# A change to a kernel

A Trainium2 kernel in raw Bass. Each change is traced through the code before it is run; then its result is given, and at the end why.

## The inputs

From the reference program:

~~~python
D_MODEL = 1024
BATCH = 1
SEQ = 256
DEPTH = 1
RET_HEADS = 4
RET_HEAD_DIM = D_MODEL // 2 // RET_HEADS
RET_WIDTH = RET_HEADS * RET_HEAD_DIM
RET_CHUNK = 128
DN_HEADS = 4
DN_HEAD_DIM = D_MODEL // 2 // DN_HEADS
DN_WIDTH = DN_HEADS * DN_HEAD_DIM
DN_CHUNK = 64
CONV_WIDTH = 4
ROPE_THETA = 10000.0
N_GROUPS = 4
EXPERTS_PER_GROUP = 8
N_EXPERTS = N_GROUPS * EXPERTS_PER_GROUP
TOP_K = 2
D_EXPERT = D_MODEL // 2
N_MOD = 6
NORM_EPS = 1e-6
IN_COLS = 4 * RET_WIDTH + 4 * DN_WIDTH + 2 * DN_HEADS
N_MIXERS = 4
EPS = 1e-6
POOL_WINDOWS = (2, 4, 8, 16)
POOL_GROUP = D_MODEL // len(POOL_WINDOWS)
S5_GROUP = 16
S5_GROUPS = D_MODEL // S5_GROUP
S5_STATE = 64
S5_DT_MIN = 1e-3
S5_DT_MAX = 1e-1
LRU_WIDTH = D_MODEL
LRU_BLOCKS = 4
LRU_BLOCK = LRU_WIDTH // LRU_BLOCKS
LRU_CONV = 4
LRU_C = 8.0
SB_HEADS = 16
SB_HEAD_DIM = D_MODEL // SB_HEADS
SB_Q_BLOCK = 128
FFN_HIDDEN = 2816
FFN_CONV = 3
_drawn_inputs = setup_inputs
def setup_inputs(seed=0):
    out = dict(first_inputs(seed))
    for name, value in second_inputs(seed + 1).items():
        if name != "x":
            out[name + "_2"] = value
    return out
def setup_inputs(seed=0):
    import zlib
    import numpy as np
    out = dict(_drawn_inputs(seed))
    spreads = {}
    factors = {'norm1_w': 3.449,
     'dn_norm_w': 4.595,
     'norm2_w': 3.37,
     'b_group': 23.52,
     'b_expert': 4.678,
     'final_norm_w': 102.77,
     'norm_mix_g_2': 74.585,
     'norm_ffn_g_2': 17.694,
     'pool_b_2': 123.33,
     'ffn_conv_b_2': 34.54}
    for name, (base, spread) in spreads.items():
        noise = np.random.default_rng([zlib.crc32(name.encode()), seed]).standard_normal(out[name].shape)
        drawn = base * np.exp(spread * noise) if base else spread * noise
        out[name] = __import__('jax').numpy.asarray(drawn.astype(out[name].dtype))
    for name, factor in factors.items():
        out[name] = (out[name] * factor).astype(out[name].dtype)
    return out
~~~

## The kernel

This version passes the check below. Parts that the changes do not touch are left out, as marked.

~~~python
from contextlib import ExitStack
import numpy as np
import concourse.bass as bass
from concourse import mybir
ALU = mybir.AluOpType
ACT = mybir.ActivationFunctionType
AX = mybir.AxisListType.X
F32 = mybir.dt.float32
F32R = mybir.dt.float32r
I32 = mybir.dt.int32
U32 = mybir.dt.uint32
R = 4
# ... lines 13 to 23 left out
class Lane:
    def __init__(self, sem):
        self.sem, self.n, self.ops = sem, 0, []
    def do(self, fn, *deps, inc=True):
        if inc:
            self.n += 1
        self.ops.append((fn, tokens(deps), (self.sem, 1) if inc else None))
        return (self.sem, self.n)
    def after(self, fn, *deps):
        return self.do(fn, (self.sem, self.n), *deps)
    def dma(self, fn, flag, *deps):
        flag[1] += 16
        self.ops.append((fn, tokens(deps), (flag[0], 16)))
        return (flag[0], flag[1])
    def wait(self, *deps):
        self.ops.append((None, tokens(deps), None))
    def play(self, eng, seen=None):
        seen = {} if seen is None else seen
        for fn, deps, up in self.ops:
            for sem, val in deps:
                if val > seen.get(sem.name, 0):
                    eng.wait_ge(sem, val)
                    seen[sem.name] = val
# ... lines 47 to 92 left out
def layout():
    at, out = 0, {}
    for k, v in constants().items():
        out[k] = (at, v.shape[1])
        at += v.shape[1]
    return out, at
def program(nc, I, out):
    where, n_const = layout()
    ctx = ExitStack()
    with ctx:
        def sb(name, shape, dt=F32):
            return ctx.enter_context(nc.sbuf_tensor(name, shape, dt))
        def sem(name):
# ... lines 106 to 108 left out
        ring = sb("ring", [128, R, 4096])
        X = sb("X", [128, 2, 1024])
        gates = sb("gates", [128, 2, 1024])
        MX = sb("MX", [128, 2, 1024])
        S = sb("S", [128, 3250])
# ... lines 114 to 117 left out
        def sa(name, shape):
            return room_a.enter_context(nc.sbuf_tensor(name, shape, F32))
# ... lines 120 to 122 left out
        hT = sa("hT", [128, 8, 256])
# ... lines 124 to 128 left out
        g2x = hT[:, 0:2, :].rearrange("p a b -> p (a b)")
# ... lines 130 to 137 left out
        ident, incl, strict, ones = cst("ident"), cst("incl"), cst("strict"), cst("ones")
        eps = cst("eps")
        s_at = [0]
        def small(n):
            a = s_at[0]
            s_at[0] += n
            assert s_at[0] <= 3250
            return S[:, a:a + n]
        pe, ve, ac, po, sp = (Lane(sem(n)) for n in ("pe_n", "ve_n", "ac_n", "po_n", "sp_n"))
        def flag(name):
            return [sem(name), 0]
        def both(a, b):
            return (a, b)
        free = [None] * 8
        turn = [0]
        kept = set()
        def bank():
            while turn[0] % 8 in kept:
                turn[0] += 1
            b = turn[0] % 8
            turn[0] += 1
# ... lines 159 to 165 stand in the diff
        def unit(src, cols, inner, *deps):
            s = rota[at_slot[0] % len(rota)]
            at_slot[0] += 1
# ... lines 169 to 176 stand in the diff
        t_e = load(f_e, C[:, :], I["consts"][:, 0:258])
        load(f_st, stacks[48:56, 0, :], I["c"].rearrange("l (m p) -> (l m) p", p=128))
        load(f_st, stacks[0:48, 0, :], I["conv_w"].rearrange("l k (m p) -> (l k m) p", p=128))
        load(f_st, stacks[56:104, 0, :], I["b_ada"].rearrange("l (m p) -> (l m) p", p=128))
        load(f_st, stacks[104:112, 0, :], I["norm1_w"].rearrange("l (m p) -> (l m) p", p=128))
        t_st = load(f_st, stacks[112:120, 0, :], I["norm2_w"].rearrange("l (m p) -> (l m) p", p=128))
        t_xl = load(f_x, X[:, :, :], I["x"].rearrange("b (n p) d -> p (b n) d", p=128))
        t_c = load(f_c, CB[:, :], I["consts"][:, 258:n_const])
        dnw, alog, dtb, rb = small(128), small(4), small(4), small(36)
        by_row = small(24).rearrange("p (a c) -> p a c", a=3)
        load(f_v, AB[:, :, :], I["w_in"][0, :, 4096:4104].rearrange("(c p) n -> p c n", p=128))
        load(f_v, dnw, I["dn_norm_w"][0, :].partition_broadcast(128))
        load(f_v, alog, I["a_log"][0, :].partition_broadcast(128))
        load(f_v, dtb, I["dt_bias"][0, :].partition_broadcast(128))
        ac.dma(lambda e: e.dma_start(posi[:, :], I["positions"].rearrange("b (n p) -> p (b n)", p=128),
                                     allow_slow_non_contiguous=True), f_v)
        load(f_v, gates[:, 0, :], I["b_ada"][0, 2048:3072].partition_broadcast(128))
        load(f_v, gates[:, 1, :], I["b_ada"][0, 5120:6144].partition_broadcast(128))
        load(f_v, by_row[:, 0, :], I["b_ada"][0, 3072:4096].rearrange("(p c) -> p c", c=8))
        load(f_v, by_row[:, 1, :], I["b_ada"][0, 4096:5120].rearrange("(p c) -> p c", c=8))
        load(f_v, by_row[:, 2, :], I["norm2_w"][0, :].rearrange("(p c) -> p c", c=8))
        load(f_v, WR[:, :, 0:4], I["w_group"][0].rearrange("(c p) n -> p c n", p=128))
        load(f_v, WR[:, :, 4:36], I["w_expert"][0].rearrange("(c p) n -> p c n", p=128))
        load(f_v, rb[:, 0:4], I["b_group"][0, :].partition_broadcast(128))
        load(f_v, rb[:, 4:36], I["b_expert"][0, :].partition_broadcast(128))
        cw2 = I["ffn_conv_w_2"].rearrange("l k (m p) -> (l k m) p", p=128)
        load(f_v, stacks[0:96, 1, :], cw2[0:96, :])
        load(f_v, stacks[0:36, 2, :], cw2[96:132, :])
        load(f_v, stacks[36:80, 2, :], I["ffn_conv_b_2"].rearrange("l (m p) -> (l m) p", p=128))
        load(f_v, stacks[80:88, 2, :], I["norm_mix_g_2"].rearrange("l (m p) -> (l m) p", p=128))
        t_v = load(f_v, stacks[88:96, 2, :], I["norm_ffn_g_2"].rearrange("l (m p) -> (l m) p", p=128))
        half = cst("nhalf")
        def rsqrt(dst, src, scale, eps_val, tmp, *deps):
            m, y, t = tmp
            k = half.to_broadcast([128, src.shape[1]])
            po.after(lambda e: e.tensor_scalar(m, src, scale, eps_val, ALU.mult, ALU.add), *deps)
            t1 = po.after(lambda e: e.tensor_tensor(y, m, k, ALU.pow), t_c)
            ve.after(lambda e: e.tensor_tensor(t, y, y, ALU.mult), t1)
            ve.after(lambda e: e.tensor_tensor(t, t, m, ALU.mult))
            ve.after(lambda e: e.tensor_scalar(t, t, -0.5, 1.5, ALU.mult, ALU.add))
            return ve.after(lambda e: e.tensor_tensor(dst, y, t, ALU.mult))
        ss, rr = small(16), small(16)
        tms = [[small(8) for _ in range(3)] for _ in range(2)]
        def row_norm(n, src, junk, *deps):
            t = ac.after(lambda e: e.activation(junk, src, ACT.Square, accum_out=ss[:, n:n + 1]), *deps)
            return rsqrt(rr[:, n:n + 1], ss[:, n:n + 1], 1.0 / 1024, 1e-6, [q[:, 0:1] for q in tms[n]], t)
        def turn_rows(dst, src, n, scale, shift, *deps):
            toks = []
            for g in range(2):
                b, ps, fr = bank()
                for c in range(4):
                    t = pe.do(lambda e, ps=ps, c=c, g=g: e.transpose(
                        ps[:, c * 128:(c + 1) * 128], src[:, (4 * g + c) * 128:(4 * g + c + 1) * 128], ident),
                        fr, *deps, inc=(c == 3))
                d = dst[:, 4 * g:4 * g + 4, n * 128:(n + 1) * 128]
                q = ps[:, :].rearrange("p (c t) -> p c t", c=4)
                if scale is None:
                    if g:
                        t = ve.do(lambda e, d=d, q=q: e.tensor_copy(d, q), t)
                    else:
                        t = ac.do(lambda e, d=d, q=q: e.copy(d, q), t)
                    free[b] = t
                    toks.append(t)
                    continue
                for c in range(4):
# ... lines 242 to 247 left out
                    elif g == 0:
                        u = ac.do(lambda e, d=d, q=q, c=c, m=m: e.activation(d[:, c, :], q[:, c, :], ACT.Identity,
                                                         scale=scale[:, m:m + 1], bias=shift[:, m:m + 1]), t)
# ... lines 251 to 256 left out
        def tokens_by(acts, w, t_w, col, width, ps, fr, deps, chunks=8):
# ... lines 258 to 281 left out
        def ada(j):
            w, t_w = unit(w_ada[:, :, 512 * j:512 * j + 512], 4096, 512, t_st)
            b, ps, fr = bank()
            for k in range(2):
                for q in range(4):
                    t = pe.do(lambda e, k=k, q=q: e.matmul(ps[32 * q:32 * q + 32, :], crep[:, 4 * k + q, :],
                                                 w[:, 4 * k + q, :], start=(k == 0), stop=(k == 1)),
                              t_w, fr, t_crep, inc=(k == 1 and q == 3))
# ... lines 290 to 328 left out
        t_hT = []
# ... lines 330 to 351 left out
        def delta_project(seg):
            w, t_w = unit(w_in[:, :, 2048 + 512 * seg:2560 + 512 * seg], 4096, 512)
# ... lines 354 to 368 left out
            consumed((pe.sem, pe.n))
# ... lines 370 to 373 left out
        b, ps_ab, fr = bank()
# ... lines 375 to 380 left out
        free[b] = t = ve.do(lambda e: e.tensor_copy(ab, ps_ab[:, 0:16].rearrange("p (n h) -> p n h", n=2)), t)
# ... lines 382 to 419 left out
        DEC, BT, ATT, AT, PM = D
        b, ps, fr = bank()
        for n in range(2):
            t = pe.do(lambda e, ps=ps, n=n: e.matmul(ps[:, 4 * n:4 * n + 4], incl, gl[:, n, :], start=True, stop=True), t_gr, fr)
        free[b] = t = ve.do(lambda e, ps=ps: e.tensor_copy(GC, ps[:, 0:8].rearrange("p (n h) -> p n h", n=2)), t)
# ... lines 425 to 441 left out
        t_br_used = (pe.sem, pe.n)
        t_seg = [[None, None] for _ in range(5)]
        t_rot = {}
        R_ = {}
        def project(seg, col, func):
            def half(n):
                if n == 0:
                    R_["w"] = unit(w_in[:, :, col:col + 512], 4096, 512)
                w, t_w = R_["w"]
# ... lines 451 to 488 left out
            t_rot[seg, n] = t_rot["last"] = po.do(lambda e: e.tensor_tensor(x2, rt[2], rt[3], ALU.add), t)
        t_rq = []
        def turn_rotated(seg):
# ... lines 492 to 496 left out
            R_["turned"] = (pe.sem, pe.n)
# ... lines 498 to 539 left out
        def ada_pair(j):
            def first():
# ... lines 542 to 546 left out
        for n in range(2):
            tl = slice(n * 128, (n + 1) * 128)
# ... lines 549 to 562 left out
        def queries(n):
            tl = slice(n * 128, (n + 1) * 128)
# ... lines 565 to 581 left out
        for level in range(7):
# ... lines 583 to 586 left out
            if level == 0:
                idb = mid(ident, 4)
                for n in range(2):
# ... lines 590 to 592 left out
                    free[b] = t_x[n] = t_xt[n] = ve.do(lambda e, idb=idb, ps=ps, n=n: e.tensor_tensor(
                        XM[:, n], idb, v4(ps), ALU.subtract), tq)
# ... lines 595 to 598 left out
            for n in range(2):
                b, ps, tq = four(lambda h, L2=L2, n=n: L2[:, n, h, :], lambda h, n=n: XM[:, n, h, :], t_l[n], t_x[n])
                t_p[level % 2][n] = tq
                free[b] = ac.do(lambda e, ps=ps, n=n: e.copy(PM[:, n], v4(ps)), tq, t_xt[n])
                prod.append(free[b])
            fill(1 if level < 3 else 2)
            for n in range(2):
                b2, ps2, tr = four(lambda h, n=n: PM[:, n, h, :], lambda h, n=n: XT[:, n, h, :], prod[n], t_xt[n])
                if level < 6:
                    b1, ps1, tr = four(lambda h, n=n: XT[:, n, h, :], lambda h, n=n: PM[:, n, h, :])
                    free[b1] = t_x[n] = ve.do(lambda e, ps1=ps1, n=n: e.tensor_tensor(
                        XM[:, n], XM[:, n], v4(ps1), ALU.subtract), tr)
                free[b2] = t_xt[n] = ve.do(lambda e, ps2=ps2, n=n: e.tensor_tensor(
                    XT[:, n], XT[:, n], v4(ps2), ALU.subtract), tr)
# ... lines 613 to 616 left out
        b, ps, t = four(lambda h: XT[:, 0, h, :], lambda h: VBT[:, 0, h, :], t_xt[0], t_xt[1], t_keep["vbt"])
        ve.do(lambda e, ps=ps: e.tensor_copy(U0, v4(ps)), t)
        free[b] = t_uk = ve.do(lambda e, ps=ps: e.tensor_tensor(
            UK, v4(ps), DEC[:, 0, :, 127:128].to_broadcast([128, 4, 128]), ALU.mult), t)
        fill(2)
        b, ps, t = four(lambda h: KT[:, h, :], lambda h: UK[:, h, :], t_uk, t_keep["kt"])
        free[b] = t_stt = ve.do(lambda e, ps=ps: e.tensor_copy(ST, v4(ps)), t)
# ... lines 624 to 626 left out
        b, ps, t = four(lambda h: qkv[:, 4 + h, 128:256], lambda h: ST[:, h, :], t_stt)
        ve.do(lambda e, ps=ps: e.tensor_tensor(VN, v4(ps), heads_bc(BE[:, 1, :]), ALU.mult), t)
        free[b] = t_vn = ve.after(lambda e: e.tensor_tensor(VN, VBT[:, 1], VN, ALU.subtract))
# ... lines 630 to 632 left out
        b, ps, t = four(lambda h: XT[:, 1, h, :], lambda h: VN[:, h, :], t_vn, t_xt[1])
        U1 = UK
        free[b] = t_u1 = ve.do(lambda e, ps=ps: e.tensor_copy(U1, v4(ps)), t)
        fill(2)
        b1, ps1, t1 = four(lambda h: ATT[:, 1, h, :], lambda h: U1[:, h, :], t_u1, t_att[1])
        jn = [XM[:, n] for n in range(2)]
        free[b0] = t = ac.do(lambda e: e.copy(O0, v4(ps0)), t0, *t_ret)
        t_mx = [None, None]
        t_mx[0] = head_norm(O0, 0, MX[:, 0, 512:1024].rearrange("p (h d) -> p h d", h=4), 4, dnw, jn[0], ve, t)
        free[bq] = ve.do(lambda e: e.tensor_tensor(O1, v4(psq), heads_bc(EG[:, 1, :]), ALU.mult), tq, *t_ret)
        free[b1] = t = ve.after(lambda e, ps1=ps1: e.tensor_tensor(O1, O1, v4(ps1), ALU.add), t1)
        t_mx[1] = head_norm(O1, 1, MX[:, 1, 512:1024].rearrange("p (h d) -> p h d", h=4), 4, dnw, jn[1], ve, t)
        kept.clear()
        fill(len(more))
        xs = nc.dram_tensor("rows_scratch", (512, 1024), F32, kind="Internal").ap()
        ys = nc.dram_tensor("pair_scratch", (1024, 512), F32, kind="Internal").ap()
        f_xs = flag("f_xs")
        ve.after(lambda e: e.scalar_tensor_tensor(modr[:, 1, :], modr[:, 1, :], 1.0, by_row[:, 2, :],
                                                  ALU.add, ALU.mult))
        t_a2 = ve.after(lambda e: e.scalar_tensor_tensor(modc[:, 3, :], modc[:, 3, :], 1.0, cols[:, 112:120],
                                                         ALU.add, ALU.mult))
        w_out = I["w_out"][0, :, :].rearrange("(c p) n -> p c n", p=128)
        w_o2 = [unit(w_out[:, :, 512 * j:512 * j + 512], 4096, 512) for j in range(2)]
        t_x1, t_h2, t_hT, t_hT2 = [None] * 2, [None] * 2, [None] * 2, []
# ... lines 657 to 663 stand in the diff
            t_hT[n] = turn_rows(hT, MX[:, n, :], n, None, None, t_mx[n], t_ret[n])
        for n in range(2):
            for j in range(2):
                w, t_w = w_o2[j]
                js = slice(512 * j, 512 * j + 512)
                b, ps, fr = bank()
                t = tokens_by(lambda k, n=n: hT[:, k, n * 128:(n + 1) * 128], w, t_w, 0, 512, ps, fr, t_hT[n])
                tmp = part_[:, j, :]
                free[b] = ve.after(lambda e, tmp=tmp, ps=ps, js=js: e.tensor_tensor(tmp, ps[:, :], gates[:, 0, js], ALU.mult), t, *t_sum)
                t_x1[n] = ve.after(lambda e, tmp=tmp, n=n, js=js: e.tensor_tensor(X[:, n, js], X[:, n, js], tmp, ALU.add))
                if n:
                    consumed(t)
            row_norm(n, X[:, n, :], MX[:, n, :], t_x1[n], *t_hT[n])
            t_h2[n] = ve.after(lambda e, n=n: e.tensor_scalar(MX[:, n, :], X[:, n, :], rr[:, n:n + 1], None, ALU.mult))
            for k in range(2):
                t_xs = ac.dma(lambda e, n=n, k=k: e.dma_start(xs[256 * k + 128 * n:256 * k + 128 * n + 128, :], MX[:, n, :]),
                              f_xs, t_h2[n])
        for n in range(2):
            t_hT2 += turn_rows(hT, MX[:, n, :], n, modc[:, 3, :], modc[:, 2, :], t_h2[n], t_a2, (pe.sem, pe.n))
        v_fin, v_psc, v_pb = room, gates[:, 0, :], vrow[:, :]
        f_w = flag("f_w")
        load(f_w, v_fin, I["final_norm_w"].partition_broadcast(128), *t_mx, t_x1[1])
        load(f_w, v_psc, I["pool_scale_2"][0, :].partition_broadcast(128))
        t_w5 = load(f_w, v_pb, I["pool_b_2"][0, :].partition_broadcast(128))
        t_pbs = po.do(lambda e: e.tensor_tensor(v_pb, v_pb, v_psc, ALU.mult), t_w5)
        b, ps_l, fr = bank()
        for n in range(2):
            for k in range(8):
                t = pe.do(lambda e, k=k, n=n: e.matmul(ps_l[:, 64 * n:64 * n + 36], hT[:, k, n * 128:(n + 1) * 128],
                                             WR[:, k, :], start=(k == 0), stop=(k == 7)),
                          t_v, fr, *t_hT2, inc=(k == 7))
        W = part_[:, :, :].rearrange("p a b -> p (a b)")
        w_at = [0]
        def ws(*shape):
            n = int(np.prod(shape))
# ... lines 699 to 701 left out
            if len(shape) == 2:
                return v.rearrange("p (a b) -> p a b", a=shape[0])
            if len(shape) == 3:
                return v.rearrange("p (a b c) -> p a b c", a=shape[0], b=shape[1])
            return v
        L = ws(2, 36)
        free[b] = ve.after(lambda e: e.tensor_tensor(
            L, ps_l[:, 0:128].rearrange("p (n c) -> p n c", n=2)[:, :, 0:36], mid(rb), ALU.add), t)
        def bc(ap, *shape):
            while len(ap.shape) < len(shape) + 1:
                ap = ap.unsqueeze(len(ap.shape))
            return ap.to_broadcast([128, *shape])
# ... lines 714 to 738 left out
        b_r, ps_r, fr = bank()
# ... lines 740 to 744 left out
        slot, cnt = ws(2, 2), ws(1)
# ... lines 746 to 753 left out
        def places(blk):
# ... lines 755 to 757 left out
            for k in range(2):
                for n in range(2):
                    i = 2 * k + n
                    t = ve.do(lambda e, i=i, k=k, n=n: e.tensor_scalar(Q[i], cst("places"), slot[:, k, n:n + 1],
                                                        cst("ids")[:, i:i + 1], ALU.is_equal, ALU.mult),
                              (ve.sem, ve.n), t_q[0])
# ... lines 764 to 768 left out
            free[b] = ve.do(lambda e: e.tensor_scalar(to[1], ps_t[:, 0:NE], 2.0, cst("half"), ALU.mult, ALU.add), t)
# ... lines 770 to 773 left out
        free[b_r] = t_flag
        gate = small(4).rearrange("p (k n) -> p k n", k=2)
        eg, zs = ws(2, 4), ws(2, 1)
        e2, den = ws(2, 1), ws(2, 1)
        t = ve.after(lambda e: e.tensor_tensor(eg, lg, bc(gm, 2, 4), ALU.subtract))
        ac.do(lambda e: e.activation(eg, eg, ACT.Exp), t)
        t = ve.after(lambda e: e.tensor_tensor(e2, m2, m1, ALU.subtract))
# ... lines 781 to 785 left out
        ve.after(lambda e: e.tensor_tensor(gate[:, 0, :], zs[:, :, 0], den[:, :, 0], ALU.mult))
        ve.after(lambda e: e.tensor_tensor(gate[:, 1, :], gate[:, 0, :], e2[:, :, 0], ALU.mult))
        assert w_at[0] <= 1024
        flat_p = proj[:, :, :, :].rearrange("p a b c -> p (a b c)")
        XG = [flat_p[64 * (i // 2):64 * (i // 2) + SLOTS, 1024 * (i % 2):1024 * (i % 2) + 1024] for i in range(4)]
        XTe = [flat_p[:, 2048 + 512 * i:2560 + 512 * i].rearrange("p (c s) -> p c s", c=8) for i in range(2)]
        HD = [flat_p[0:SLOTS, 3072 + 512 * i:3584 + 512 * i] for i in range(2)]
# ... lines 793 to 795 left out
        w1, w3, w2 = I["w1"][0], I["w3"][0], I["w2"][0]
        for i in range(2):
            t_zero = po.do(lambda e, i=i: e.memset(flat_p[:, 1024 * i:1024 * i + 1024], 0.0), (ve.sem, t_h2[1][1]), t_hT2[-1])
        def experts(jobs, lanes, load, done, flags, banks_free, first, aside=None):
            p_, v_, a_, g_ = lanes
            f_g, f_s = flags
            g_tok, y_tok, x_tok, xt_tok, h_tok, hd_tok, ht_tok = {}, {}, {}, {}, {}, {}, {}
# ... lines 803 to 807 left out
            def gather(i):
                e_, blk = jobs[i]
                col = e_ * NBLK + blk
                g_tok[i] = g_.dma(lambda e: e.indirect_dma_start(
                    XG[i % 4], None, xs, bass.IndirectOffsetOnAxis(ap=idx[0:SLOTS, 0, col:col + 1], axis=0),
                    bounds_check=511, oob_is_err=False), f_g[i % 4], *first, x_tok.get(i - 4))
            def turn_x(i):
                b, ps, fr = nb()
                src = XG[i % 4].rearrange("s (p c) -> s c p", c=8)
                r0 = 64 * (i % 4 // 2)
                for c in range(8):
                    t = p_.do(lambda e, c=c: e.transpose(ps[:, c * SLOTS:(c + 1) * SLOTS], src[:, c, :],
                                                         ident[r0:r0 + SLOTS, r0:r0 + SLOTS]), fr, g_tok[i], inc=(c == 7))
                x_tok[i] = t
                banks_free[b] = t = v_.do(lambda e: e.tensor_tensor(
                    XTe[i % 2], ps[:, :].rearrange("p (c s) -> p c s", c=8),
                    modr[:, 1, :].unsqueeze(2).to_broadcast([128, 8, SLOTS]), ALU.mult), t, h_tok.get(i - 2))
# ... lines 825 to 840 stand in the diff
            def turn_h(i):
                b, ps, fr = nb()
                src = HD[i % 2].rearrange("s (p c) -> s c p", c=4)
                for c in range(4):
                    t = p_.do(lambda e, c=c: e.transpose(ps[:, c * SLOTS:(c + 1) * SLOTS], src[:, c, :],
                                                         ident[0:SLOTS, 0:SLOTS]), fr, hd_tok[i], inc=(c == 3))
                ht_tok["pe", i] = t
                banks_free[b] = ht_tok[i] = v_.do(lambda e: e.tensor_copy(
                    HTe[i % 2], ps[:, 0:4 * SLOTS].rearrange("p (c s) -> p c s", c=4)), t, y_tok.get(("pe", i - 2)))
# ... lines 850 to 864 stand in the diff
                    ys, bass.IndirectOffsetOnAxis(ap=idx[:, 1, col:col + 1], axis=0), YS[i % 2], None,
                    bounds_check=1023, oob_is_err=False), f_s[i % 2], t)
            N = len(jobs)
            for i in range(4):
                gather(i)
            turn_x(0)
            up(0)
            turn_x(1)
            for i in range(N):
                if i + 1 < N:
                    up(i + 1)
                turn_h(i)
# ... lines 877 to 882 left out
                    aside()
            return [y_tok[N - 2], y_tok[N - 1]]
        fcol = small(192)
        for i in range(2):
            ve.do(lambda e, i=i: e.tensor_copy(g2x[64 * i:64 * i + 64, :], gates[64 * i:64 * i + 64, 1, 512 * i:512 * i + 512]),
                  (ve.sem, ve.n), t_idx)
        t_aside = {}
        def aside():
            b, ps, fr = bank()
            pe.do(lambda e: e.transpose(ps[:, 0:96], stacks[0:96, 1, :], ident[0:96, 0:96]), fr, t_v, inc=False)
            t = pe.do(lambda e: e.transpose(ps[:, 96:192], stacks[0:96, 2, :], ident[0:96, 0:96]))
            free[b] = t_aside["fcol"] = ve.after(lambda e: e.tensor_copy(fcol, ps[:, 0:192]), t)
# ... lines 895 to 906 stand in the diff
        po.wait((f_xs[0], f_xs[1]), t_zero)
        split = {id(l): len(l.ops) for l in (pe, ve, ac, po, sp)}
        o_pe, o_ve, o_ac, o_po, o_sp = (Lane(sem(n)) for n in ("o_pe", "o_ve", "o_ac", "o_po", "o_sp"))
        last_used = (pe.sem, pe.n)
        o_flag = [flag(f"o{i}") for i in range(3)]
# ... lines 912 to 926 stand in the diff
        t_more = experts(jobs, (o_pe, o_ve, o_ac, o_po), load_more, done_more,
                         ([flag(f"og{i}") for i in range(4)], [flag("oy0"), flag("oy1")]), o_free, (t_idx_all, *t_ys, last_used))
        o_po.wait(*t_more)
        for lane in (o_ve, o_ac, o_sp, o_pe):
            lane.wait((o_pe.sem, o_pe.n), (o_ve.sem, o_ve.n), (o_ac.sem, o_ac.n))
        for i in range(3):
            o_sp.wait((o_flag[i][0], o_flag[i][1]))
        po.wait(*t_ys)
        mark = small(1)
        t_join = po.do(lambda e: e.memset(mark, 0.0))
        YP = pool_[:, 0:4096].rearrange("p (q n c) -> p q n c", q=2, n=2)
        q0 = at_slot[0]
        rota[:] = [rota[(q0 + i) % (R + 3)] for i in range(R + 3)]
        rota[:] = [i for i in rota if i < R]
        at_slot[0] = 0
        after_ring = last_read[R:]
        lateb, t_band = unit(I["late"].unsqueeze(1), 1536, 1536)
        band = lateb[:, 0, :].rearrange("p (g c) -> p g c", g=4)
        w_pool, t_wp = unit(I["pool_w_2"][0].rearrange("g (c p) d -> p (g c) d", p=128), 2048, 256)
        w_f = I["ffn_w_in_2"][0].rearrange("(c p) (a n) -> p c a n", p=128, a=2)
        w_o = I["ffn_w_out_2"][0].rearrange("(c p) n -> p c n", p=128)
        ac.wait(*after_ring)
        room_a.close()
        AH, AL = (sb(k, [128, 22, 256], F32R) for k in ("act_h", "act_l"))
        WH, WL = (sb(k, [128, 2, 2048], F32R) for k in ("w_h", "w_l"))
        HH, HL = (sb(k, [128, 8, 256], F32R) for k in ("h_h", "h_l"))
        f_y = [flag("f_y0"), flag("f_y1")]
        t_y, t_m2, t_hm = [None] * 2, [None] * 2, [None] * 2
        for n in range(2):
            for q in range(2):
                r0 = 512 * q + 256 * n
# ... lines 958 to 977 stand in the diff
            b, ps, fr = bank()
            cc = slice(c * 128, (c + 1) * 128)
            pe.do(lambda e, ps=ps, cc=cc, g=g: e.matmul(ps[:, 0:128], MX[:, 0, cc], band[:, g, 0:128],
                                     start=True, stop=True), t_hm[0], fr, t_band, inc=False)
            pe.do(lambda e, ps=ps, cc=cc, g=g: e.matmul(ps[:, 128:256], MX[:, 0, cc], band[:, g, 128:256],
                                     start=True, stop=False), inc=False)
            t = pe.do(lambda e, ps=ps, cc=cc, g=g: e.matmul(ps[:, 128:256], MX[:, 1, cc], band[:, g, 256:384],
                                         start=False, stop=True), t_hm[1])
            s = fcol[:, 176 + c:177 + c]
            if c % 2:
                free[b] = ac.do(lambda e, ps=ps, s=s, c=c: e.activation(hT[:, c, :], ps[:, 0:256], ACT.Copy, scale=s), t)
            else:
# ... lines 990 to 995 stand in the diff
                b, ps, fr = bank()
                for g in (2 * gg, 2 * gg + 1):
                    o = 256 * (g % 2)
                    for c in range(2):
                        t = pe.do(lambda e, ps=ps, c=c, o=o, g=g, n=n: e.matmul(
# ... lines 1001 to 1007 stand in the diff
        t_pool = t
        t_n3 = [None] * 2
        for n in range(2):
            row_norm(n, X[:, n, :], MX[:, n, :], t_x3[n], t_pool)
            t_n3[n] = ve.after(lambda e, n=n: e.tensor_scalar(MX[:, n, :], X[:, n, :], rr[:, n:n + 1], None, ALU.mult))
        t_hT = []
        for n in range(2):
            for g in range(2):
                b, ps, fr = bank()
                for c in range(4):
                    m = 4 * g + c
                    t = pe.do(lambda e, ps=ps, n=n, c=c, m=m: e.transpose(ps[:, c * 128:(c + 1) * 128],
                                                    MX[:, n, m * 128:(m + 1) * 128], ident),
                              fr, t_n3[n], inc=(c == 3))
                tl = slice(n * 128, (n + 1) * 128)
                for c in range(4):
                    m = 4 * g + c
                    th = ac.do(lambda e, ps=ps, m=m, tl=tl, c=c: e.activation(HH[:, m, tl], ps[:, c * 128:(c + 1) * 128], ACT.Copy,
                                                      scale=fcol[:, 184 + m:185 + m]), t, t_y[1], t_pool)
                for c in range(4):
                    m = 4 * g + c
                    free[b] = ve.do(lambda e, ps=ps, m=m, tl=tl, c=c: e.scalar_tensor_tensor(
# ... lines 1030 to 1070 stand in the diff
            for a in range(2):
                ps, b, y, t, tap = st[h, a]
                for r in (1, 0):
                    o = 2 - r
                    t = ve.after(lambda e, y=y, ps=ps, tap=tap, r=r, o=o: e.scalar_tensor_tensor(
                        y[:, o:256], ps[:, 0:256 - o], tap[r], y[:, o:256], ALU.mult, ALU.add), t)
                free[b] = st[h, a, "t"] = t
        def gated(h):
            y0, y1 = st[h, 0][2], st[h, 1][2]
            t = ac.do(lambda e: e.activation(y1, y1, ACT.Silu), st[h, 1, "t"])
            st[h, "p"] = po.do(lambda e: e.tensor_tensor(y0, y0, y1, ALU.mult), t, st[h, 0, "t"])
        def act_high(h):
            y0 = st[h, 0][2]
            st[h, "h"] = ac.do(lambda e: e.copy(AH[:, h, :], y0), st[h, "p"])
        def act_low(h):
            y0 = st[h, 0][2]
            t_act[h] = ve.do(lambda e: e.tensor_tensor(AL[:, h, :], y0, AH[:, h, :].bitcast(F32), ALU.subtract),
                             st[h, "h"])
            t_tmp[2 * (h % 4)] = t_tmp[2 * (h % 4) + 1] = t_act[h]
        def three(ps, pairs, deps):
            for i, ((ah, al), (bh, bl), st_, sp_) in enumerate(pairs):
                pe.do(lambda e, ah=ah, bh=bh, st_=st_: e.matmul(ps, ah, bh, start=st_, stop=False), *deps, inc=False)
# ... lines 1093 to 1100 stand in the diff
            done = []
            for a in range(2):
                b, ps, fr = bank()
                t = three(ps[:, 0:256], [((wh[:, k, a, :], wl[:, k, a, :]), (HH[:, k, :], HL[:, k, :]), k == 0, k == 7)
                                         for k in range(8)], (t_cv[h], fr, *t_hT))
                done.append((b, ps, t))
            t_w_used[h % 2] = t
            nxt = high(h + 2)
            for a, (b, ps, t) in enumerate(done):
                m = h + 22 * a
                y = TH[:, 2 * (h % 4) + a, :]
                tap = [fcol[:, 44 * r + m:44 * r + m + 1] for r in range(4)]
                t = ac.do(lambda e, y=y, ps=ps, tap=tap: e.activation(y, ps[:, 0:256], ACT.Identity, scale=tap[2], bias=tap[3]),
# ... lines 1114 to 1118 left out
            lower(h + 2, *nxt)
# ... lines 1120 to 1127 left out
        acc = [bank() for _ in range(4)]
        for h in range(22, 33):
            wh = WH[:, h % 2, :].rearrange("p (c n) -> p c n", c=2)
            wl = WL[:, h % 2, :].rearrange("p (c n) -> p c n", c=2)
            for k in range(2):
                kk = 2 * (h - 22) + k
                for a, (b, ps, fr) in enumerate(acc):
                    n, j = a // 2, a % 2
                    tl, js = slice(n * 128, (n + 1) * 128), slice(512 * j, 512 * j + 512)
                    t = three(ps[:, :], [((AH[:, kk, tl], AL[:, kk, tl]), (wh[:, k, js], wl[:, k, js]),
                                          kk == 0, kk == 21)], (t_cv[h], fr, t_act[kk]))
            t_w_used[h % 2] = t
            if h + 2 < 33:
                lower(h + 2, *high(h + 2))
        f_o = flag("f_o")
        o_r = out.rearrange("b (n p) d -> p (b n) d", p=128)
        for a, (b, ps, fr) in enumerate(acc):
            n, j = a // 2, a % 2
            js = slice(512 * j, 512 * j + 512)
            tt = ve.after(lambda e, ps=ps, n=n, js=js: e.tensor_tensor(X[:, n, js], X[:, n, js], ps[:, :], ALU.add), t)
            t_o = ac.dma(lambda e, n=n, js=js: e.dma_start(o_r[:, n, js], X[:, n, js]), f_o, tt)
# ... lines 1149 to 1198 left out
~~~

## The check

Each version is built for the chip and then run in the instruction-level simulator with its race detector on. The run must end, and the outputs must be finite and agree with the reference within bounds. A version can fail by a data race, a semaphore race, a deadlock, NaN or inf, wrong values, a read of memory that it has not written, or a refusal by the build. The simulator fills memory that was never written with NaN and refuses most reads of bytes that still belong to an earlier tile.

## Change 1, to the kernel above

~~~diff
--- before.py
+++ after.py
@@ -159,7 +159,8 @@
             return b, PS[b], free[b]
         slots = [ring[:, i, :] for i in range(R)] + [arena[:, i, :] for i in range(3)]
         slot_flag = [flag(f"slot{i}") for i in range(R + 3)]
-        last_read = [None] * (R + 3)
+        half_flag = [flag(f"half{i}") for i in range(R + 3)]
+        last_read, first_read = [None] * (R + 3), [None] * (R + 3)
         rota = list(range(R))
         held = []
         at_slot = [0]
@@ -169,8 +170,25 @@
             held.append(s)
             dst = slots[s][:, 0:cols].rearrange("p (a b) -> p a b", b=inner)
             return dst, sp.dma(lambda e: e.dma_start(dst, src), slot_flag[s], last_read[s], *deps)
-        def consumed(t):
-            last_read[held.pop(0)] = t
+        def halves(*srcs):
+            ss_, views, toks = [], [], []
+            for src in srcs:
+                s = rota[at_slot[0] % len(rota)]
+                at_slot[0] += 1
+                held.append(s)
+                ss_.append(s)
+                views.append(slots[s].rearrange("p (a b) -> p a b", b=src.shape[2]))
+            for s, src, v in zip(ss_, srcs, views):
+                a = src.shape[1] // 2
+                toks.append([sp.dma(lambda e, v=v, src=src, a=a: e.dma_start(v[:, 0:a, :], src[:, 0:a, :]), half_flag[s],
+                                    first_read[s])])
+            for s, src, v, tk in zip(ss_, srcs, views, toks):
+                a = src.shape[1] // 2
+                tk.append(sp.dma(lambda e, v=v, src=src, a=a: e.dma_start(v[:, a:, :], src[:, a:, :]), slot_flag[s], last_read[s]))
+            return list(zip(views, toks))
+        def consumed(t, first=None):
+            s = held.pop(0)
+            last_read[s], first_read[s] = t, first or t
         f_e, f_st, f_c, f_x, f_v = flag("f_e"), flag("f_st"), flag("f_c"), flag("f_x"), flag("f_v")
         def load(flag_, dst, src, *deps):
             return ac.dma(lambda e: e.dma_start(dst, src), flag_, *deps)
@@ -657,7 +675,7 @@
         q0 = at_slot[0]
         done_all = tuple((l.sem, l.n) for l in (pe, ve, ac, po))
         for i in range(3):
-            last_read[R + i] = done_all
+            last_read[R + i] = first_read[R + i] = done_all
         rota[:] = [q0 % R, (q0 + 1) % R, R, R + 1, R + 2, (q0 + 2) % R, (q0 + 3) % R]
         at_slot[0] = 0
         for n in range(2):
@@ -825,16 +843,18 @@
                 xt_tok[i] = v_.do(lambda e: e.tensor_tensor(
                     XTe[i % 2], XTe[i % 2], modr[:, 0, :].unsqueeze(2).to_broadcast([128, 8, SLOTS]), ALU.add), t)
             def up(i):
-                (u1, t1), (u3, t3) = load("w1", jobs[i]), load("w3", jobs[i])
+                (u1, t1), (u3, t3) = load(("w1", "w3"), jobs[i])
                 b, ps, fr = nb()
                 for k in range(8):
                     p_.do(lambda e, k=k: e.matmul(ps[0:SLOTS, :], XTe[i % 2][:, k, :], u1[:, k, :],
-                                                  start=(k == 0), stop=(k == 7)), fr, xt_tok[i], t1, inc=False)
+                                                  start=(k == 0), stop=(k == 7)), fr, xt_tok[i], t1[k // 4], inc=False)
                     t = p_.do(lambda e, k=k: e.matmul(ps[64:64 + SLOTS, :], XTe[i % 2][:, k, :], u3[:, k, :],
-                                                      start=(k == 0), stop=(k == 7)), t3, inc=(k == 7))
+                                                      start=(k == 0), stop=(k == 7)), t3[k // 4], inc=(k % 4 == 3))
+                    if k == 3:
+                        first_h = t
                 h_tok[i] = t
-                done(t)
-                done(t)
+                done(t, first_h)
+                done(t, first_h)
                 t = a_.do(lambda e: e.activation(SL[i % 2], ps[0:SLOTS, :], ACT.Silu), t, hd_tok.get(i - 2))
                 banks_free[b] = hd_tok[i] = v_.do(lambda e: e.tensor_tensor(
                     HD[i % 2], SL[i % 2], ps[64:64 + SLOTS, :], ALU.mult), t, ht_tok.get(("pe", i - 2)))
@@ -850,15 +870,17 @@
             def down(i):
                 e_, blk = jobs[i]
                 col = e_ * NBLK + blk
-                u2, t2 = load("w2", jobs[i])
+                (u2, t2), = load(("w2",), jobs[i])
                 b, ps, fr = nb()
                 for k in range(4):
                     p_.do(lambda e, k=k: e.matmul(ps[0:SLOTS, :], HTe[i % 2][:, k, :], u2[:, k, 0:512],
-                                                  start=(k == 0), stop=(k == 3)), fr, ht_tok[i], t2, inc=False)
+                                                  start=(k == 0), stop=(k == 3)), fr, ht_tok[i], t2[k // 2], inc=False)
                     t = p_.do(lambda e, k=k: e.matmul(ps[64:64 + SLOTS, :], HTe[i % 2][:, k, :], u2[:, k, 512:1024],
-                                                      start=(k == 0), stop=(k == 3)), inc=(k == 3))
+                                                      start=(k == 0), stop=(k == 3)), inc=(k % 2 == 1))
+                    if k == 1:
+                        first_h = t
                 y_tok["pe", i] = t
-                done(t)
+                done(t, first_h)
                 banks_free[b] = t = v_.do(lambda e: e.tensor_tensor(YS[i % 2], ps[:, :], g2x[:, :], ALU.mult),
                                           t, y_tok.get(i - 2))
                 y_tok[i] = g_.dma(lambda e: e.indirect_dma_start(
@@ -895,12 +917,11 @@
             for blk in range(1, NBLK):
                 t_aside["idx"] = places(blk)
         srcs = {"w1": (w1, 8), "w3": (w3, 8), "w2": (w2, 4)}
-        n_loads = [0]
-        def load_main(kind, job):
+        def weights(kind, job):
             w, c = srcs[kind]
-            n_loads[0] += 1
-            return unit(w[job[0]].rearrange("(p c) n -> p c n", c=c), 4096, 4096 // c,
-                        None)
+            return w[job[0]].rearrange("(p c) n -> p c n", c=c)
+        def load_main(kinds, job):
+            return halves(*[weights(kind, job) for kind in kinds])
         t_ys = experts([(e, 0) for e in range(NE)], (pe, ve, ac, po), load_main, consumed,
                        ([flag(f"g{i}") for i in range(4)], [flag("y0"), flag("y1")]), free, (t_idx, t_xs, t_zero), aside)
         t_idx_all, t_fcol = t_aside["idx"], t_aside["fcol"]
@@ -912,15 +933,17 @@
         o_used = [None] * 3
         order = {"w1": 0, "w3": 1, "w2": 2}
         pend = []
-        def load_more(kind, job):
-            w, c = srcs[kind]
-            s = order[kind]
-            dst = ring[:, s, :].rearrange("p (a b) -> p a b", b=4096 // c)
-            src = w[job[0]].rearrange("(p c) n -> p c n", c=c)
-            t = o_sp.dma(lambda e: e.dma_start(dst, src), o_flag[s], last_used, o_used[s])
-            pend.append(s)
-            return dst, t
-        def done_more(t):
+        def load_more(kinds, job):
+            got = []
+            for kind in kinds:
+                s = order[kind]
+                src = weights(kind, job)
+                dst = ring[:, s, :].rearrange("p (a b) -> p a b", b=src.shape[2])
+                t = o_sp.dma(lambda e, dst=dst, src=src: e.dma_start(dst, src), o_flag[s], last_used, o_used[s])
+                pend.append(s)
+                got.append((dst, (t, t)))
+            return got
+        def done_more(t, first):
             o_used[pend.pop(0)] = t
         o_free = list(free)
         jobs = [(e, blk) for e in range(NE) for blk in range(1, NBLK)]
@@ -958,20 +981,37 @@
                 t_y[n] = ac.dma(lambda e, q=q, n=n, r0=r0: e.dma_start(
                     YP[:, q, n, :], ys[r0:r0 + 256, :].rearrange("(p h) c -> p (h c)", h=2)), f_y[n], t_join,
                     (pe.sem, pe.n), (ve.sem, ve.n))
-        for n in range(2):
+        sv, sq_ = small(2), small(2)
+        t_r = [None] * 2
+        V = [YP[:, 0, n, :] for n in range(2)]
+        def combine(n):
             y0, y1 = YP[:, 0, n, :], YP[:, 1, n, :]
-            ve.after(lambda e, y0=y0, n=n: e.scalar_tensor_tensor(X[:, n, :], y0, gate[:, 0, n:n + 1], X[:, n, :],
+            ve.after(lambda e: e.scalar_tensor_tensor(X[:, n, :], y0, gate[:, 0, n:n + 1], X[:, n, :],
                                                       ALU.mult, ALU.add), t_y[n])
-            t_m2[n] = ve.after(lambda e, y1=y1, n=n: e.scalar_tensor_tensor(X[:, n, :], y1, gate[:, 1, n:n + 1], X[:, n, :],
-                                                                ALU.mult, ALU.add))
-        for n in range(2):
-            row_norm(n, X[:, n, :], MX[:, n, :], t_m2[n])
-            t_m2[n] = ve.after(lambda e, n=n: e.scalar_tensor_tensor(X[:, n, :], X[:, n, :], rr[:, n:n + 1], v_fin,
-                                                                ALU.mult, ALU.mult), t_w5)
-        for n in range(2):
-            t = row_norm(n, X[:, n, :], MX[:, n, :], t_m2[n])
-            t_hm[n] = ac.do(lambda e, n=n: e.activation(MX[:, n, :], X[:, n, :], ACT.Copy, scale=rr[:, n:n + 1]), t)
-            t_m2[n] = po.do(lambda e, n=n: e.tensor_tensor(X[:, n, :], X[:, n, :], v_pb, ALU.add), t_hm[n], t_pbs)
+            t = ve.after(lambda e: e.scalar_tensor_tensor(X[:, n, :], y1, gate[:, 1, n:n + 1], X[:, n, :],
+                                                          ALU.mult, ALU.add))
+            t2 = ve.after(lambda e: e.tensor_tensor(V[n], X[:, n, :], v_fin, ALU.mult), t_w5)
+            ac.after(lambda e: e.activation(MX[:, n, :], X[:, n, :], ACT.Square, accum_out=ss[:, n:n + 1]), t)
+            t3 = (ac.sem, ac.n)
+            t4 = ac.after(lambda e: e.activation(MX[:, n, :], V[n], ACT.Square, accum_out=sv[:, n:n + 1]), t2)
+            return t3, t4
+        def norm_again(n, t3, t4):
+            r1 = rr[:, n:n + 1]
+            t = rsqrt(r1, ss[:, n:n + 1], 1.0 / 1024, 1e-6, [q[:, 0:1] for q in tms[n]], t3)
+            t_r[n] = t
+            q1, q2 = sq_[:, n:n + 1], sv[:, n:n + 1]
+            ve.after(lambda e: e.tensor_tensor(q1, r1, r1, ALU.mult))
+            t = ve.after(lambda e: e.tensor_tensor(q2, q2, q1, ALU.mult), t4)
+            rsqrt(q1, q2, 1.0 / 1024, 1e-6, [q[:, 4:5] for q in tms[n]], t)
+            t = ve.after(lambda e: e.tensor_tensor(q1, q1, r1, ALU.mult))
+            t_hm[n] = ac.do(lambda e: e.activation(MX[:, n, :], V[n], ACT.Copy, scale=q1), t)
+        s0 = combine(0)
+        s1 = combine(1)
+        norm_again(0, *s0)
+        norm_again(1, *s1)
+        for n in range(2):
+            t_m2[n] = ve.after(lambda e, n=n: e.scalar_tensor_tensor(X[:, n, :], V[n], rr[:, n:n + 1], v_pb,
+                                                                ALU.mult, ALU.add), t_pbs)
         t_d = []
         for c in range(8):
             g = c // 2
@@ -990,6 +1030,44 @@
                 free[b] = ve.do(lambda e, s=s, ps=ps, c=c: e.tensor_scalar(hT[:, c, :], ps[:, 0:256], s, None, ALU.mult), t)
             t_d.append(free[b])
         consumed(t)
+        t_w_used = [None] * 2
+        raw = {}
+        def part_of(h):
+            if h < 22:
+                if h % 2 == 0:
+                    raw["w"] = unit_in(h // 2)
+                w, t_w = raw["w"]
+                return w[:, :, 128 * (h % 2):128 * (h % 2) + 128], t_w, h % 2 == 1
+            k = h - 22
+            if k % 2 == 0:
+                nk = min(4, 22 - 2 * k)
+                raw["w"] = unit(w_o[:, 2 * k:2 * k + nk, :], 1024 * nk, 1024)
+                raw["s"] = held.pop()
+            w, t_w = raw["w"]
+            o = 2 * (k % 2)
+            return w[:, o:o + 2, :], t_w, k % 2 == 1 or k == 10
+        def unit_in(u):
+            s = rota[at_slot[0] % len(rota)]
+            at_slot[0] += 1
+            raw["s"] = s
+            dst = slots[s].rearrange("p (c a n) -> p c a n", c=8, a=2)
+            for a in range(2):
+                t = sp.dma(lambda e, a=a: e.dma_start(dst[:, :, a, :], w_f[:, :, a, 256 * u:256 * u + 256]),
+                           slot_flag[s], last_read[s], t_y[1])
+            return slots[s].rearrange("p (c n) -> p c n", c=16), t
+        def high(h):
+            src, t_w, last = part_of(h)
+            dst = WH[:, h % 2, :].rearrange("p (c n) -> p c n", n=src.shape[2])
+            t = ac.do(lambda e: e.copy(dst, src), t_w, t_y[1], t_w_used[h % 2])
+            low = WL[:, h % 2, :].rearrange("p (c n) -> p c n", n=src.shape[2])
+            return src, dst, low, t, last, raw["s"]
+        t_cv = {}
+        def lower(h, src, dst, low, t, last, slot):
+            t_cv[h] = ve.do(lambda e: e.tensor_tensor(low, src, dst.bitcast(F32), ALU.subtract), t)
+            if last:
+                last_read[slot] = t_cv[h]
+        for h in range(2):
+            lower(h, *high(h))
         t_x3 = [None] * 2
         for n in range(2):
             for gg in range(2):
@@ -1001,7 +1079,7 @@
                             ps[:, o:o + 256], hT[:, 2 * g + c, n * 128:(n + 1) * 128], w_pool[:, 2 * g + c, :],
                             start=(c == 0), stop=(c == 1)), fr, t_wp, t_d[2 * g], t_d[2 * g + 1])
                 gs = slice(512 * gg, 512 * gg + 512)
-                tmp = YP[:, 0, n, gs]
+                tmp = YP[:, 1, n, gs]
                 free[b] = ve.do(lambda e, tmp=tmp, ps=ps, gs=gs: e.tensor_tensor(tmp, ps[:, :], v_psc[:, gs], ALU.mult), t, t_w5)
                 t_x3[n] = ve.after(lambda e, tmp=tmp, n=n, gs=gs: e.tensor_tensor(X[:, n, gs], X[:, n, gs], tmp, ALU.add), t_m2[n])
         consumed(t)
@@ -1030,41 +1108,6 @@
                         HL[:, m, tl], ps[:, c * 128:(c + 1) * 128], fcol[:, 184 + m:185 + m],
                         HH[:, m, tl].bitcast(F32), ALU.mult, ALU.subtract), th)
                 t_hT.append(free[b])
-        t_w_used = [None] * 2
-        raw = {}
-        def part_of(h):
-            if h < 22:
-                if h % 2 == 0:
-                    raw["w"] = unit_in(h // 2)
-                w, t_w = raw["w"]
-                return w[:, :, 128 * (h % 2):128 * (h % 2) + 128], t_w, h % 2 == 1
-            k = h - 22
-            if k % 2 == 0:
-                nk = min(4, 22 - 2 * k)
-                raw["w"] = unit(w_o[:, 2 * k:2 * k + nk, :], 1024 * nk, 1024)
-            w, t_w = raw["w"]
-            o = 2 * (k % 2)
-            return w[:, o:o + 2, :], t_w, k % 2 == 1 or k == 10
-        def unit_in(u):
-            s = rota[at_slot[0] % len(rota)]
-            at_slot[0] += 1
-            held.append(s)
-            dst = slots[s].rearrange("p (c a n) -> p c a n", c=8, a=2)
-            for a in range(2):
-                t = sp.dma(lambda e, a=a: e.dma_start(dst[:, :, a, :], w_f[:, :, a, 256 * u:256 * u + 256]),
-                           slot_flag[s], last_read[s], t_y[1])
-            return slots[s].rearrange("p (c n) -> p c n", c=16), t
-        def high(h):
-            src, t_w, last = part_of(h)
-            dst = WH[:, h % 2, :].rearrange("p (c n) -> p c n", n=src.shape[2])
-            t = ac.do(lambda e: e.copy(dst, src), t_w, t_y[1], t_w_used[h % 2])
-            low = WL[:, h % 2, :].rearrange("p (c n) -> p c n", n=src.shape[2])
-            return src, dst, low, t, last
-        t_cv = {}
-        def lower(h, src, dst, low, t, last):
-            t_cv[h] = ve.do(lambda e: e.tensor_tensor(low, src, dst.bitcast(F32), ALU.subtract), t)
-            if last:
-                consumed(t_cv[h])
         TH = MX[:, :, :].rearrange("p n (a t) -> p (n a) t", t=256)
         t_tmp, t_act, st = [None] * 8, [None] * 22, {}
         def convolve(h):
@@ -1093,8 +1136,6 @@
                 pe.do(lambda e, ah=ah, bl=bl: e.matmul(ps, ah, bl, start=False, stop=False), inc=False)
                 t = pe.do(lambda e, al=al, bh=bh, sp_=sp_: e.matmul(ps, al, bh, start=False, stop=sp_), inc=(i == len(pairs) - 1))
             return t
-        for h in range(2):
-            lower(h, *high(h))
         for h in range(22):
             wh = WH[:, h % 2, :].rearrange("p (c a n) -> p c a n", c=8, a=2)
             wl = WL[:, h % 2, :].rearrange("p (c a n) -> p c a n", c=8, a=2)
~~~

### Trace

1. The hunks, in the diff's order.
- New `half_flag` (seven semaphores) and list `first_read`.
- `halves()` splits a slot load into two DMAs, and `consumed` takes a second token.
- The arena entries also set `first_read`.
- `up` and `down` wait per half, and PE increments twice per job.
- `load_main` and `load_more` take a tuple of kinds; `done_more` takes `first`.
- The tail uses `combine` and `norm_again`, with `V` = `YP[:, 0, n, :]` and two new `small(2)`.
- The weight helpers and the conversions for h = 0, 1 move ahead of the pool matmuls, and `held` handling changes.
- The pool product `tmp` moves to `YP[:, 1, n, gs]`.

2. Do the byte halves agree between kinds that share a slot? w1 and w3 are 8 x 512, so a = 4 gives columns 0:2048. w2 is 4 x 1024, so a = 2 gives columns 0:2048 too. `first_h` is taken at k = 3 on `u3` (k = 1 in `down`), where `inc` is true. PE completes matmuls in program order (the Trainium skill, TensorE page), so every first-half read is finished when that token arrives. The split closes.

3. Can a half be read early? k = 0 waits `t1[0]` and `t3[0]`; k = 4 waits `t1[1]` and `t3[1]`, since `t1[k // 4]` changes there. In `down`, `t2[k // 2]` changes at k = 2. Each half is awaited before its first read.

4. Can two DMAs fill one count? `half_flag[s]` gets 16 per load. The next load of it waits `first_read[s]`, a PE token behind a wait for the previous 16. `slot_flag[s]` gets only the second half, behind `last_read[s]`. One DMA is in flight per semaphore, as the DMA page asks. A later whole-slot `unit` waits for `last_read`, which follows both halves.

5. First trips: `rota` is q0, q0+1, R, R+1, R+2, q0+2, q0+3. Job 0 takes positions 0 and 1 for w1 and w3. `up(1)` is issued before `down(0)`, so it takes positions 2 and 3, and `down(0)` takes 4. `up(2)` takes 5 and 6, the `w_o2` slots, whose `consumed(t)` ran at n = 1 and set both lists. Arena slots have `done_all` in both lists. `held` gains two and loses two in `up`, and one and one in `down`, so FIFO order holds. SP waits only on PE tokens of earlier jobs, so no cycle forms.

6. The overflow path: `load_more` returns `(dst, (t, t))` per kind, so both index forms work. `(u2, t2), = load(("w2",), ...)` unpacks one pair. `done_more(t, first)` is always called with two arguments. `pend` is pushed 0, 1 and popped twice, then 2. It closes.

7. Arithmetic of the tail. Before: z = X r1 v_fin, then r2 from mean z². Now V = X v_fin, `q2` = sv r1², r2 = rsqrt(q2/1024 + eps), `q1` = r2 r1, MX = V q1, and X = V r1 + v_pb. These are equal, with eps in the same places. `rr` still holds r1 when `t_m2` reads it, because the next `row_norm` comes after `t_x3`.

8. Ordering in the tail. V overwrites y0 after the VectorE instruction that read it, and `ve.after` waits on its own semaphore. Square of X waits `t`, and Square of V waits `t2`. `rsqrt` on GpSimd waits `t3`; `t4` enters through `q2`. Does the final X write race with Square reading X? The chain t3, GpSimd, `rsqrt` on VectorE precedes `t_m2`. The second `rsqrt` uses columns 4:5 of eight-wide scratch and waits for `t`. The MX copy waits through `t4` for the second Square. All operands are SBUF; GpSimd touches no PSUM.

9. `small(2)` twice adds four columns under `assert s_at[0] <= 3250`. The printed requests come to several hundred columns; others are left out, so the total cannot be formed.

10. `tmp` in `YP[:, 1, n, gs]`: y1 was last read by `combine` on VectorE, many `ve.after` steps earlier. V stays intact for `t_m2`, and the second product does not touch it. Closed.

11. The moved helpers. `late` and `w_pool` take ring positions 0 and 1; `unit_in(0)` takes position 2 and serves both h = 0 and h = 1. `held` then contains only `w_pool`, so the later `consumed(t)` pops the right slot. For h >= 22, `unit` pushes and `held.pop()` removes the same entry. `raw["s"]` stays the same for an odd h, and `lower` stores `last_read[slot]`. `nxt` has six elements for six parameters. `t_w_used`, `raw`, `w_f`, `WH` and `WL` are defined before use.

12. Does converting early hit live bytes? `hT` was made by `sa`, and `room_a.close()` precedes `WH` and `WL`, yet the pool phase still writes and reads `hT`. Formerly the WH copy sat on ScalarE after the HH copies, which wait `t_pool`. Now it waits only `t_w`, `t_y[1]` and ScalarE's queue position, so an overlap with `hT` would race with PE's pool reads.

13. Offsets, if the new tensors start at the base of the freed room: AH and AL are 22528 bytes each, so WH runs 45056 to 61440 and WL 61440 to 77824. `hT` is 8192 bytes, with the room's declarations ahead of it left out. If tensors of at most 36864 bytes precede it, `hT` lies under AH and AL, which are written much later. If the arena (49152 bytes) alone precedes it, WH covers it. The same question applies to `pool_`, which carries YP. The printed lines establish no overlap. The explicit `t_pool` on the HH copies, against only `t_y[1]` on `high`, hints weakly that WH is clear of them.

14. Can the early conversions hang? ScalarE waits for an SP load behind `last_read` and `t_y[1]`. VectorE's `lower` waits for ScalarE's copy. Neither waits for the pool matmuls. The pool matmuls need `t_d`, queued earlier. No cycle.

15. Weighing: the split loads, the tail algebra and the slot bookkeeping close. Ranked risks are WH or WL over `hT` or YP (a data race), then the unseen `S` total (a build assertion). The riskiest access is the early WH write; the printed `t_w, t_y[1]` orders it after the old room's work but not after the pool reads, so it rests on unseen placement. No failure is shown, and a pass is the likelier forecast.

Verdict before the run: it passes the check (chance of passing: 66 in 100).

### Result

The version passed the check.

## Why change 1 passed

A near version failed with a data race:

~~~text
RaceCondition: Single-core race (core 0)
WRITE(ring) without proper synchronization with prior op READ(ring) which is PE instruction #1919, but this WRITE is only synchronized with PE instructions through #1910. The current op is SDMA packets on HWDGE queue of SP (qSPDynamicHW) engines 0,1,2,3,4,5,6,7,8,9,10,11,12,13,14,15 (#222 on engine 0).
Prior Instruction I-7400 :  PE Matmult out=[dt.float32@ps4_set:[[512, 128], [1, 256]]] in=[dt.float32@ring_set+4096:[[16384, 128], [1, 256]], dt.float32@hT_set+128:[[2048, 128], [1, 128]]] start_tensor_calc=True stop_tensor_calc=False tile_size=(128, 128) tile_position=(0, 0)  update:S[pe_n]++1
[cut]
~~~

From that version to this one:

~~~diff
--- before.py
+++ after.py
@@ -1043,4 +1043,5 @@
                 nk = min(4, 22 - 2 * k)
                 raw["w"] = unit(w_o[:, 2 * k:2 * k + nk, :], 1024 * nk, 1024)
+                raw["s"] = held.pop()
             w, t_w = raw["w"]
             o = 2 * (k % 2)
@@ -1049,5 +1050,5 @@
             s = rota[at_slot[0] % len(rota)]
             at_slot[0] += 1
-            held.append(s)
+            raw["s"] = s
             dst = slots[s].rearrange("p (c a n) -> p c a n", c=8, a=2)
             for a in range(2):
@@ -1060,10 +1061,10 @@
             t = ac.do(lambda e: e.copy(dst, src), t_w, t_y[1], t_w_used[h % 2])
             low = WL[:, h % 2, :].rearrange("p (c n) -> p c n", n=src.shape[2])
-            return src, dst, low, t, last
+            return src, dst, low, t, last, raw["s"]
         t_cv = {}
-        def lower(h, src, dst, low, t, last):
+        def lower(h, src, dst, low, t, last, slot):
             t_cv[h] = ve.do(lambda e: e.tensor_tensor(low, src, dst.bitcast(F32), ALU.subtract), t)
             if last:
-                consumed(t_cv[h])
+                last_read[slot] = t_cv[h]
         for h in range(2):
             lower(h, *high(h))
~~~

The place that could break is the ownership of the `w_pool` slot once the first two conversions run ahead of the pool matmuls. At that point `held` contains the `w_pool` slot. In the near version `unit_in(0)` did `held.append(s)` behind it, and `lower(1, ...)` with `last` true called `consumed(t_cv[h])`. `held.pop(0)` then took the `w_pool` slot and gave it a VectorE token, while the pool's own `consumed(t)` released the other slot. The ring has four slots, so `unit_in(3)` comes back to the `w_pool` one and waits only for that token and `t_y[1]`, neither of which follows the pool matmuls. The message fits: the prior read is a Matmult from `ring_set+4096` and `hT_set+128`, which is slot 1, first `w_pool` block, n = 1. The write is an SP DMA synchronized with PE only through #1910, not #1919; that it is `unit_in(3)`'s load is likely.

Here `raw["s"] = s` and `last_read[slot] = t_cv[h]` name the slot directly, so `consumed(t)` after the pool loop still releases `w_pool` with a PE token. The deciding rule comes from the code: `consumed` releases the oldest held slot, whoever calls it. The pass says nothing of the chip.

The trace in hindsight. The forecast was right. Step 11 decided it: "the later `consumed(t)` pops the right slot", which is exactly the fault of the near version. One sentence of step 5 is false as written: "SP waits only on PE tokens of earlier jobs" leaves out the first trip, where the loads into the arena slots wait for `done_all`, which also holds VectorE, ScalarE and GpSimd tokens; those tokens come from work queued before the experts, so the conclusion that no cycle forms stands. In step 1, "twice per job" is true only of `up` and `down` taken separately. The other steps hold as far as the print shows. Steps 12 and 13 rested on left-out declarations: whether `WH` or `WL` covers `hT` or `YP` could not be read from the print, and the byte sums there (45056, 61440, 77824, 36864) recount correctly. Step 9's `S` total also rested on left-out requests. The pass settles these in the simulator: no race was found on the early `WH` write and the assertion on `S` held. Step 15 named that write as the riskiest access; the slot order of step 11 was at least as delicate, as the near run shows.

To carry over. When a load and its conversion are moved ahead of another user of the same first-in-first-out release list, work out which slot each release call pops, and check that the next load of that slot waits for its last reader.
